# A change to a kernel

A Trainium2 kernel in raw Bass. Each change is traced through the code before it is run; then its result is given, and at the end why.

## The inputs

From the reference program:

~~~python
D_MODEL = 1024
BATCH = 1
SEQ = 512
DEPTH = 2
GRID_W = 64
Q_BLOCK = 128
ROPE_THETA = 10000.0
EPS = 1e-6
GQA_HEADS = 8
GQA_KV_HEADS = 2
GQA_GROUP = GQA_HEADS // GQA_KV_HEADS
GQA_HEAD_DIM = 64
GQA_WIDTH = GQA_HEADS * GQA_HEAD_DIM
GQA_KV_WIDTH = GQA_KV_HEADS * GQA_HEAD_DIM
MLA_HEADS = 8
MLA_Q_RANK = 256
MLA_KV_RANK = 128
MLA_NOPE_DIM = 64
MLA_ROPE_DIM = 32
MLA_V_DIM = 64
MLA_QK_DIM = MLA_NOPE_DIM + MLA_ROPE_DIM
MLA_WIDTH = MLA_HEADS * MLA_V_DIM
MIX_WIDTH = GQA_WIDTH + MLA_WIDTH
IN_SIZES = (GQA_WIDTH, GQA_KV_WIDTH, GQA_KV_WIDTH, MLA_Q_RANK, MLA_KV_RANK + MLA_ROPE_DIM)
IN_WIDTH = sum(IN_SIZES)
IN_OFFSETS = tuple(int(v) for v in np.cumsum(IN_SIZES)[:-1])
MEM_TOKENS = 256
MEM_HEADS = 4
MEM_HEAD_DIM = 128
MEM_WIDTH = MEM_HEADS * MEM_HEAD_DIM
N_EXPERTS = 16
EXPERT_FF = 512
EC_CAPACITY_FACTOR = 2
CHUNK = 64
D_MIX = D_MODEL
A_WIDTH = D_MIX // 4
A_HEADS = 4
A_HEAD_DIM = A_WIDTH // A_HEADS
A_BLOCK = 128
POOL_WINDOWS = (2, 4, 8, 16)
def setup_inputs(seed=0):
    out = dict(first_inputs(seed))
    for name, value in second_inputs(seed + 1).items():
        if name != "x":
            out[name + "_2"] = value
    return out
def setup_inputs(seed=0):
    import zlib
    import numpy as np
    out = dict(_drawn_inputs(seed))
    spreads = {}
    factors = {'ln_mem': 7.04, 'ln_mem_kv': 4.555, 'a_vnorm_g_2': 4.468, 'conv_b_2': 2.714}
    for name, (base, spread) in spreads.items():
        noise = np.random.default_rng([zlib.crc32(name.encode()), seed]).standard_normal(out[name].shape)
        drawn = base * np.exp(spread * noise) if base else spread * noise
        out[name] = __import__('jax').numpy.asarray(drawn.astype(out[name].dtype))
    for name, factor in factors.items():
        out[name] = (out[name] * factor).astype(out[name].dtype)
    return out
~~~

## The kernel

This version passes the check below. Parts that the changes do not touch are left out, as marked.

~~~python
from contextlib import ExitStack
import concourse.bass as bass
from concourse import mybir
F32 = mybir.dt.float32
F32R = mybir.dt.float32r
ALU = mybir.AluOpType
ACT = mybir.ActivationFunctionType
AX = mybir.AxisListType
EPS = 1e-6
KB = 1024
NT = 4
D = 1024
NSTAGE = 6
NW = 3
LAG = 5
NS = 39
N1 = 13
V1 = dict(ln_mix=(0, 8), ln_mem=(8, 8), ln_mem_kv=(16, 8), ln_ffn=(24, 8), qn=(32, 1), kn=(33, 1),
          mla_q=(34, 2), mla_kv=(36, 1), on=(37, 8))
NV1 = 45
V2 = dict(norm1=(0, 8), a_vnorm=(8, 2), b_scale=(10, 2), c_norm=(12, 4), norm2=(16, 8),
          conv_w=(24, 132), conv_b=(156, 44))
NV2 = 200
NV = 2 * (NV1 + NV2)
C_ID, C_RT, C_B64, C_ONE, C_IOTA, C_MH = 0, 128, 256, 258, 259, 323
NC0 = 339
NCH = 268
B0 = 16512
OX, OH, OA, OST, OWH, OWL, OT, OC = (k * KB for k in (0, 16, 48, 136, 160, 172, 184, 196))
class Signal:
    def __init__(self, sem, step=1):
        self.sem, self.step, self.n, self.val, self.strict = sem, step, 0, {}, False
    def mark(self, *keys):
        self.n += self.step
        for k in keys:
            self.val[k] = self.n
        return self.sem, self.step
    def point(self, *key):
        self.val[key] = self.n
    def at(self, *key):
        assert not self.strict or key in self.val, key
        return self.sem, self.val.get(key, 0)
    def free(self, b, n):
        return self.sem, self.val.get(("free", b, n), 0)
class Queue:
    def __init__(self, eng):
        self.eng, self.seen = eng, {}
    def wait_ge(self, sem, value):
        if self.seen.get(id(sem), 0) < value:
            self.eng.wait_ge(sem, value)
            self.seen[id(sem)] = value
class Dry:
    def same(self, *a, **k):
        return self
# ... lines 55 to 57 left out
SEQ = dict(mix=(4, 0, 1, 2, 3, 5, 6, 7), mem=(0, 1, 2, 3))
POS = {kind: {p: i for i, p in enumerate(seq)} for kind, seq in SEQ.items()}
SQ_PAST = {0: 4, 5: 1, 6: 2, 7: 3}
def place(i):
    if N1 <= i < N1 + 3:
        return NS + i - N1
    return i if i < N1 else (i - 3) % NS
class Order:
    def __init__(self):
        self.steps, self.later, self.last = [], [], []
        self.banks = [dict(i=i, held=False, since=0, n=0) for i in range(8)]
        self.turn = 0
        self.cur = self.loaded = self.split = 0
        self.limit = NCH
        self.rel = set()
        self.held = None
        self.sbank = {}
        self.rb = []
    def do(self, *step):
        self.steps.append(step)
    def take(self):
        b = min((b for b in self.banks if not b["held"]), key=lambda b: b["since"])
        b["held"] = True
        b["n"] += 1
        return b["i"], b["n"] - 1
    def drop(self, u):
        b = self.banks[u[0]]
        assert b["held"] and b["n"] - 1 == u[1]
        self.turn += 1
        b["held"], b["since"] = False, self.turn
    def tick(self):
        now, self.later = self.later, []
        for f in now:
            f()
        last, self.last = self.last, []
        for f in last:
            f()
    def flush(self):
        while self.later or self.last:
            self.tick()
    def load(self, after=None):
        i = self.loaded
        if i >= min(NCH, self.limit):
            return
        self.loaded += 1
        self.do("load", i, after)
# ... lines 104 to 117 left out
    def half_split(self, l, h):
        i = self.split
        self.do("wlo_half", l, i, h)
        if h:
            self.split += 1
            self.load()
    def low_weights(self):
        for i in self.held:
            self.do("wlo", i)
        self.held = []
    def chunk(self, ahead=2):
        i = self.cur
        self.cur += 1
        while self.split <= i + ahead:
            if not self.do_split():
                break
        assert self.split > i
        return i
    def fm(self, src, ns, N=512):
        i = self.chunk()
        u = self.take()
        self.do("fm", i, u, src, N)
        self.rel.add(i)
        if ns is not None:
            self.do("rs", ns, i, u, 128)
        return i, u
    def tm(self, src, K, ntile, out, before={}):
        us = [self.take() for _ in range(ntile)]
# ... lines 146 to 157 left out
    def feat(self, s, ntile, k):
        us = [self.take() for _ in range(4)]
        self.do("feat", s, us, ntile, k)
        for u in us:
            self.drop(u)
    def om(self, src, K, h, out, before={}):
        us = [self.take() for _ in range(4)]
        for c in range(K // 2):
            if c in before:
                before[c]()
            i = self.chunk()
            for j in range(4):
                if (c, j) in before:
                    before[c, j]()
                last = c == K // 2 - 1
                self.do("om", i, us[j], src, c, j, last, j == 3)
                if last:
                    out(4 * h + j, us[j], ("om", i, j))
            self.rel.add(i)
    def residual(self, ns):
        def go(f, u, key):
            self.do("add", (ns,), f, u, key)
            self.drop(u)
            self.prep(ns, f)
        return go
    def prep(self, ns, f):
        self.do("prep", ns, f)
        if f:
            self.do("low", ns, f - 1)
        if f == 7:
            self.do("low", ns, 7)
    def scale(self, ns, between=lambda: None):
        if ns != 6:
            u = self.take()
# ... lines 192 to 212 left out
        def third():
            two.append(self.fm(s, None))
# ... lines 215 to 219 left out
    def spread(self, l, tile, then):
        def rows():
            rb, past = self.rb.pop(0)
            self.do("rows", l, tile, rb, past)
            def turned():
                u = self.take()
                self.do("turned", l, tile, rb, u)
                self.rb.append((rb, (l, tile)))
                then(u)
            self.later.append(turned)
        self.later.append(rows)
    def attention(self, kind, l, npair, nhead, nk, step, between):
        KT = nk // 128
# ... lines 233 to 235 left out
        def scores(u):
            b = self.take()
            self.do("scores", kind, l, u, b)
            self.drop(b)
        def turn_p(u):
            b = self.take()
            self.do("turn_p", kind, l, u, b)
            self.drop(b)
        def values(p, kt):
            if kt == 0:
                ub[p] = self.take()
            self.do("values", kind, l, p, kt, ub[p])
            if kt == KT - 1:
                self.do("att_out", kind, l, p, ub[p])
                self.drop(ub[p])
                if kind == "mix":
                    self.att_sums(l, p)
        plan = {}
        for i, p in enumerate(SEQ[kind]):
            for kt in range(KT):
                plan.setdefault(per * (i + 1) - 1 + LAG + (step * kt if i < npair - 1 else kt), []).append((p, kt))
        for i in range(max(plan) + 1):
# ... lines 258 to 265 left out
            if 0 <= i - 3 < nu:
                turn_p(i - 3)
    def att_sums(self, l, p):
        g = p // 4
        def sums():
# ... lines 271 to 274 left out
            if p % 4 == 3:
                self.do("oscale", l, g, u)
                self.drop(u)
                def fin(b2):
# ... lines 279 to 281 left out
                    def fin1(j):
                        self.do("y", l, g, j, b2)
                        if g == 0 and j < 3:
                            self.later.append(lambda: fin1(j + 1))
                        elif j < 3:
                            fin1(j + 1)
                        elif g == 1:
                            self.drop(b2)
                    fin1(0)
                self.spread(l, "o%d" % g, fin)
        self.later.append(sums if p == 7 else lambda: self.later.append(lambda: self.later.append(sums)))
    def mixer(self, l):
        s = ("mix", l)
# ... lines 295 to 300 left out
        def proj(tile):
            i, u = ready.pop(0) if ready else self.fm(s, ns)
            self.do("proj", l, tile, u, i)
            self.drop(u)
        def lat(name, tiles):
            def st1():
                u = self.take()
                self.do("stat", l, name, u)
                self.drop(u)
                def fin(b2):
                    self.do("lat", l, name, b2)
                    self.drop(b2)
                self.spread(l, name, fin)
            self.later.append(st1)
# ... lines 315 to 324 left out
        def head_tile(tile):
            proj(tile)
            self.tick()
            def st1():
# ... lines 329 to 331 left out
                def st2(b2):
                    self.do("head_norm", l, tile, b2)
                    self.drop(b2)
                    def st3():
                        b3 = self.take()
                        self.do("head_rot", l, tile, b3)
                        self.drop(b3)
                        if tile in ("k", "q0"):
                            self.later.append(lambda: self.last.append(lambda: self.do("heads", l, tile)))
                    self.later.append(st3)
                self.spread(l, tile, st2)
# ... lines 343 to 351 left out
        def turn_v():
            u = self.take()
            self.do("turn_v", l, u)
            self.drop(u)
# ... lines 356 to 376 left out
        def between(n):
            j, r = divmod(n - 4, 8)
            if 0 <= j < 3 and r < 4:
                self.do(("head_hi", "head_lo")[r % 2], l, "q%d" % (j + 1), r // 2)
            if n in halves:
                self.do("whi_half", l, self.split, halves[n])
            if n - 1 in halves:
                self.half_split(l, halves[n - 1])
# ... lines 385 to 388 left out
        def rows():
            self.tick()
            self.do("mem_rows", l)
        self.om(("y", l), 8, 0, self.residual(3 * l + 1), {(0, 1): self.tick, 1: self.tick, (1, 2): rows, 3: self.flush})
        self.om(("y", l), 8, 1, self.residual(3 * l + 1),
                {c: lambda c=c: self.feat(("memkv", l), 2, 4 * c - 4) for c in (1, 2)})
    def memory(self, l):
        self.do("point", "memory", l)
# ... lines 397 to 399 left out
        def key(j):
            i, u = self.fm(("memkv", l), None, 256)
            self.do("mem_k", l, j, u, i)
            self.drop(u)
        key(0)
        key(1)
        self.scale(ns, lambda: key(2))
        key(3)
        def vout(m, u, i):
            self.do("mem_v", l, m, u, i)
            self.drop(u)
# ... lines 411 to 414 left out
        def query(j):
            i, u = self.fm(("mem", l), ns)
            self.do("mem_q", l, j, u, i)
            self.drop(u)
        def scores(d):
            u = self.take()
            self.do("mscores", l, d, u)
            self.drop(u)
        def turn_p(d):
            u = self.take()
            self.do("mturn", l, d, u)
            self.drop(u)
        def values(p):
            u = self.take()
            for kt in range(2):
                self.do("values", "mem", l, p, kt, u)
            self.do("att_out", "mem", l, p, u)
            self.drop(u)
        def share(d):
            self.do("mshare", l, d)
# ... lines 435 to 440 left out
        query(2)
        turn_p(0)
        scores(2)
        turn_p(1)
        scores(3)
        share(2)
        share(3)
        query(3)
        turn_p(2)
        scores(4)
        turn_p(3)
        scores(5)
        values(0)
        share(4)
        share(5)
        values(1)
        scores(6)
        turn_p(4)
        scores(7)
        share(6)
        turn_p(5)
        share(7)
        def both():
            values(2)
            turn_p(7)
        def last():
            values(3)
            self.do("point", "mem_done", l)
            for i in range(26, 34):
                self.do("eload", l, i, ("mem_done",))
        self.om(("mo", l), 4, 0, self.residual(3 * l + 2), {(0, 1): lambda: turn_p(6), (0, 2): both, (0, 3): last})
        self.om(("mo", l), 4, 1, self.residual(3 * l + 2))
        assert self.split == self.limit
        for j in range(NSTAGE):
            self.do("eload", l, 3 + j, ("split", self.limit - NSTAGE + j))
        self.do("point", "mem_out", l)
        for j in range(34, 38):
            self.do("eload", l, j, ("mem_out",))
    def moe(self, l):
        self.do("point", "moe", l)
        n = 192
        self.eload, self.ecur = NS + 3, 0
        def used(i):
            if place(i) >= NS:
                return
            if self.eload < n:
                self.do("eload", l, self.eload, ("chunk", i))
                self.eload += 1
            elif 3 <= place(i) < 3 + NSTAGE:
                self.limit = NCH
                self.load(("echunk", l, i))
        i, u = self.fm(("moe", l), None)
        assert self.split == self.cur == self.limit
        self.do("point", "router", l)
        u2 = self.take()
        self.do("nstat", 3 * l + 2, u2)
        self.drop(u2)
        for j in (*range(16, 22), 13, *range(38, 41)):
# ... lines 499 to 506 left out
        def xtok(k):
            for m, half in parts[:k]:
                u = self.take()
                self.do("xtok", l, m, half, u)
                self.drop(u)
                if half:
                    self.do("xstore", l, m)
            del parts[:k]
# ... lines 515 to 519 left out
        xtok(len(parts))
        self.do("xg", l)
        for j in range(14, 16):
            self.do("eload", l, j, ("stored",))
        u2 = self.take()
        self.do("topk", l, u, u2)
        self.drop(u)
        self.drop(u2)
        u2 = self.take()
        self.do("count", l, u2)
        self.drop(u2)
        def choose(j):
            self.do("select", l, j)
            u = self.take()
            self.do("gate", l, j, u)
            self.drop(u)
            if j < 2:
                self.do("fetch", l, j)
        def turn_x(j):
            for h in range(2):
                u = self.take()
                self.do("xT", l, j, h, u)
                self.drop(u)
            if 0 < j < 7:
                self.do("fetch", l, j + 1)
        def gate_up(j):
            G, U = self.take(), self.take()
            for kc in range(4):
                if kc == 1 and j == 0:
                    turn_x(0)
                if kc == 3 and 0 < j < 7:
                    tact(j - 1)
                if 0 < 4 * j + kc < 8:
                    choose(4 * j + kc)
                for o, u in enumerate((G, U)):
                    a = self.ecur
                    self.ecur += 2
                    self.do("expert1", l, j, kc, o, u, a)
                    used(a)
                    used(a + 1)
            self.do("act", l, j, G, U)
            self.drop(G)
            self.drop(U)
        def tact(j):
            u = self.take()
            self.do("tact", l, j, u)
            self.drop(u)
        def down(j, ks=(0, 1, 2, 3), hs=(0, 1)):
            if 0 in ks and 0 in hs:
                self.Y = [self.take(), self.take()]
            for k in ks:
                a = self.ecur + 2 * k
                self.do("expert2", l, j, k, hs, self.Y, a)
                if 1 in hs:
                    used(a)
                    used(a + 1)
            if 3 in ks:
                for h in hs:
                    yout(j, h)
                if 1 in hs:
                    self.ecur += 8
        def yout(j, h):
            self.do("yout", l, j, h, self.Y[h])
            self.drop(self.Y[h])
        def scatter(j, between=None):
            for f in range(8):
                if f == 5 and between:
                    between()
                u = self.take()
                self.do("scatter", l, j, f, u)
                self.do("add", ("e", l, j), f, u, ("scatter", l, j, f))
                self.drop(u)
                if j == 7:
                    self.prep(3 * l + 3, f)
        choose(0)
        u = self.take()
        self.do("gx", l, u)
        self.drop(u)
        self.do("eload", l, 41, ("fetched",))
        for j in range(7):
            gate_up(j)
            turn_x(j + 1)
            if j > 1:
                scatter(j - 2)
            if j:
                self.do("selT", l, j - 1)
            if 0 < j < 6:
                down(j - 1)
        down(5, (0, 1, 2))
        tact(6)
        down(5, (3,))
        down(6, (0, 1))
        scatter(5)
        self.do("selT", l, 6)
        down(6, (2, 3))
        gate_up(7)
        self.do("rope_load", l)
        scatter(6, lambda: tact(7))
        self.do("selT", l, 7)
        down(7, (0, 1))
        down(7, (2, 3), (0,))
        self.do_split()
        down(7, (2, 3), (1,))
        self.do_split()
        self.do("point", "experts", l)
        scatter(7)
    def mixer2(self, l):
# ... lines 627 to 634 left out
        def parts():
            for n in range(8):
                if self.yf[n] and not self.yt[n] and self.pairs > n // 2 - (n > 5):
                    self.do("part", l, n)
                    self.yt[n] = True
        def first():
            if ready:
                return ready.pop(0)
            i, u = self.fm(s, None)
            self.do("rs", ns, i, u, 128)
            return i, u
# ... lines 646 to 651 left out
                def gate_rows():
                    for m in range(NT):
                        u = self.take()
                        self.do("g_rows", l, m, u)
                        self.drop(u)
                    def gate_mix():
                        for j in range(2):
                            u = self.take()
                            self.do("g_mix", l, j, u)
                            self.drop(u)
                    self.later.append(gate_mix)
                self.later.append(gate_rows)
            self.later.append(gate_stat)
        def means(j):
            self.do("means", l, j)
            def blend():
                u = self.take()
                self.do("blend", l, j, u)
                self.drop(u)
                self.yf[2 + j] = True
                if j == 0:
                    self.later.append(lambda: means(1))
            self.later.append(blend)
        def intra(p, keys, then):
            for j in keys:
                for h in (2 * p, 2 * p + 1):
                    u = self.take()
                    self.do("intra", l, h, j, u)
                    self.drop(u)
            self.later.append(then)
        def pair(p):
            intra(p, (0, 1), lambda: intra(p, (2, 3), lambda: values(p)))
        def values(p):
            self.pairs = p + 1
# ... lines 686 to 692 left out
                def spreads():
                    u = self.take()
                    self.do("r_stat", l, p, u)
                    self.drop(u)
                    def scaled(b2):
                        self.do("r_scaled", l, p, b2)
                        self.drop(b2)
                        self.yf[4 + p] = True
                        parts()
                    self.spread(l, "r%d" % p, scaled)
# ... lines 703 to 708 left out
        for j in range(2):
# ... lines 710 to 715 left out
            else:
                self.later.append(lambda: means(0))
        def vout(m, u, i):
            self.do("V2", l, m, u, i)
            self.drop(u)
        def between(c):
            if l == 0:
                self.do("lnf", 2 * c)
                self.do("lnf", 2 * c + 1)
            self.tick()
        self.tm(s, 8, NT, vout, {c: lambda c=c: between(c) for c in range(4)})
        for n in range(8):
            i, u = self.fm(s, ns)
# ... lines 729 to 731 left out
            def turn(n=n):
                u = self.take()
                self.do("rot2", l, n, u)
                self.drop(u)
                if n % 2:
                    self.later.append(lambda: pair(n // 2))
            self.later.append(turn)
        for n in range(6):
# ... lines 740 to 748 left out
        parts()
        def last():
            self.flush()
            parts()
        self.om(("y2", l), 8, 0, self.residual(7 + 2 * l), {1: self.tick, 2: self.tick, 3: last})
        assert not self.later and all(self.yt)
        self.om(("y2", l), 8, 1, self.residual(7 + 2 * l))
    def ffn(self, l):
        s = ("ffn", l)
# ... lines 758 to 762 left out
        for n in range(len(tiles) + 4):
# ... lines 764 to 775 left out
            self.low_weights()
            if n >= 3 and n % 2:
                j = (n - 3) // 2
                if j < 22:
# ... lines 780 to 785 left out
        if l == 0:
            self.om(("inner", l), 22, 0, self.residual(8))
            self.om(("inner", l), 22, 1, self.residual(8))
            return
        def turn(m):
            for half in range(2):
                u = self.take()
                self.do("xt", m, half, u)
                self.drop(u)
        self.do("fg_load", l)
        def close(h):
            def go(m, u, i):
                self.do("close", m, h, u, i)
                self.drop(u)
                if h and m:
                    self.do("point", "closing", m - 1)
                    self.do("final", m - 1)
            return go
        self.tm(("inner", l), 22, NT, close(0), {2 * m + 2: lambda m=m: turn(m) for m in range(NT)})
        self.tm(("inner", l), 22, NT, close(1))
        self.do("point", "closing", NT - 1)
        self.do("final", NT - 1)
    def whole(self):
        self.load()
        self.do("start")
        for _ in range(NSTAGE - 1):
            self.load()
        self.do("start2")
        self.do_split()
        us = [self.take() for _ in range(8)]
        self.do("x_turn", us)
        for f, u in enumerate(us):
            self.do("x_copy", f, u)
            self.drop(u)
# ... lines 820 to 834 left out
def acts_of(hi, lo, n):
    return [(hi[:, k, :], lo[:, k, :]) for k in range(n)]
def f(ap):
    return ap.bitcast(F32)
class Layout:
    def __init__(self, nc, ps, dram):
        self.ps, self.dram = ps, dram
        n = [0]
        def at(name, off, shape, dt=F32):
            n[0] += 1
            return nc.alloc_sbuf_tensor_at(f"{name}_{n[0]}", shape, dt, offset=B0 + off)
        def A(name, off, shape, dt=F32):
            return at(name, OA + off, shape, dt)
        def T(name, off, shape, dt=F32):
            return at(name, OT + off, shape, dt)
# ... lines 850 to 912 left out
        PT = [A(f"PT{i}", (60, 68, 34, 52)[i] * KB, [128, 4, 512]) for i in range(4)]
# ... lines 914 to 926 left out
        self.xin = at("xin", OH, [128, 8, 128])
# ... lines 928 to 934 left out
        self.Sel = T("Sel", 4 * KB, [128, 4, 256], F32R)
# ... lines 936 to 945 left out
        xg = [T("xg0", 0, [128, 2, 256]), T("xg1", 8 * KB, [128, 2, 256])]
        self.xg = [xg[m // 2][:, m % 2, :] for m in range(NT)]
# ... lines 948 to 993 left out
    def pair(self, kind, l, p, h):
        if kind == "mem":
            return ([(self.qT[:, p, :], self.kT[:, p, :])], lambda kt: self.mV[:, kt, 128 * p:128 * p + 128],
                    128 ** -0.5)
        if p < 4:
            q, j = self.qs[2 * p + h], p // 2
            return ([(q, self.kh[j][:, :]), (q, self.kl[j][:, :])], lambda kt: self.vg[:, kt, 64 * j:64 * j + 64],
                    64 ** -0.5)
        j = 2 * (p - 4) + h
        return [(self.mq[:, j, :], self.mk[:, j, :])], lambda kt: self.vm[:, kt, 64 * j:64 * j + 64], 96 ** -0.5
# ... lines 1004 to 1017 left out
SLOT = dict(c0=0, c1=1, ckv=2, k=3, q0=4, q1=0, q2=1, q3=2)
STAT = dict(cq=(("c0", "c1"), 16, 1, 1.0 / 256), ck=(("ckv",), 20, 1, 1.0 / 128), k=(("k",), 24, 2, 1.0 / 64))
STAT |= {f"q{j}": ((f"q{j}",), 32 + 8 * j, 2, 1.0 / 64) for j in range(4)}
COL = {n: s[1:3] for n, s in STAT.items()} | {"o0": (16, 1), "o1": (20, 1)} | {f"r{p}": (32, 2) for p in range(4)}
NHEAD = dict(mix=2, mem=1)
NKEY = dict(mix=512, mem=256)
VEC0 = {"mix": "ln_mix", "memkv": "ln_mem_kv", "mem": "ln_mem", "moe": "ln_ffn"}
SRC = {0: ("mix", 0), 1: ("mem", 0), 2: ("moe", 0), 3: ("mix", 1), 4: ("mem", 1), 5: ("moe", 1), 6: ("mix2", 0),
       7: ("ffn", 0), 8: ("mix2", 1), 9: ("ffn", 1)}
ROWS = {ns: 8 if ns == 6 else 0 for ns in range(10)}
def gain(M, s, l, k):
    if (s, l) == ("mix2", 0):
        return M.lng1[:, k:k + 1]
    if s in VEC0:
        c = l * NV1 + V1[VEC0[s]][0] + k
    else:
        c = 2 * NV1 + l * NV2 + V2[{"mix2": "norm1", "ffn": "norm2"}[s]][0] + k
    return M.vecs[:, c:c + 1]
def vec1(M, l, n, k=0):
    c = l * NV1 + V1[n][0] + k
    return M.vecs[:, c:c + 1]
def vec2(M, l, n, k=0):
    c = 2 * NV1 + l * NV2 + V2[n][0] + k
    return M.vecs[:, c:c + 1]
def all_before(q, S, *point):
    q.wait_ge(*S.pe.at("point", *point))
    q.wait_ge(*S.act.at("point", *point))
    q.wait_ge(*S.dve.at("point", *point))
    q.wait_ge(*S.pool.at("point", *point))
def pe_program(eng, S, M, steps):
    q, pe = Queue(eng), eng
    def claim(u):
        b, n = u
        if n:
            q.wait_ge(*S.act.free(b, n - 1))
            q.wait_ge(*S.dve.free(b, n - 1))
        return M.ps[b]
    def warm(o, n):
        for _ in range(n):
            pe.matmul(o[:, 0:128], M.ident, M.ident, start=True, stop=True)
    def operand(src, k):
        s, l = src
        q.wait_ge(*S.act.at("hi", src, k))
        if s == "y" and k < 4:
            q.wait_ge(*S.pool.at("lo", src, k))
        else:
            q.wait_ge(*S.dve.at("lo", src, k))
        return M.acts[src][k]
    q.wait_ge(*S.c0.at("c0"))
    for name, *a in steps:
# ... lines 1068 to 1130 left out
        elif name == "fm":
# ... lines 1132 to 1142 left out
            t.then_inc(*S.pe.mark(("w", i), ("fm", i)))
        elif name == "om":
            i, u, src, c, j, last, lastj = a
            q.wait_ge(*S.whi.at("w", i))
            q.wait_ge(*S.wlo.at("w", i))
# ... lines 1148 to 1150 left out
            for kk in range(2):
                r = slice(kk * 512 + 128 * j, kk * 512 + 128 * j + 128)
                h, lo = M.whi[i % NW][:, r], M.wlo[i % NW][:, r]
                ah, al = operand(src, 2 * c + kk)
                pe.matmul(o, h, ah, start=c == 0 and kk == 0, stop=False)
                pe.matmul(o, lo, ah, start=False, stop=False)
                t = pe.matmul(o, h, al, start=False, stop=last and kk == 1)
            if last and lastj:
                t.then_inc(*S.pe.mark(("om", i, j), ("w", i)))
            elif last:
                t.then_inc(*S.pe.mark(("om", i, j)))
            elif lastj:
                t.then_inc(*S.pe.mark(("w", i)))
        elif name == "tm":
            i, u, src, c, m, last, lastm = a
            q.wait_ge(*S.whi.at("w", i))
            q.wait_ge(*S.wlo.at("w", i))
# ... lines 1168 to 1170 left out
            for kk in range(2):
                h, lo = (w[i % NW][:, kk * 512:(kk + 1) * 512] for w in (M.whi, M.wlo))
                ah, al = (y[:, m * 128:(m + 1) * 128] for y in operand(src, 2 * c + kk))
                pe.matmul(o, ah, h, start=c == 0 and kk == 0, stop=False)
                pe.matmul(o, ah, lo, start=False, stop=False)
                t = pe.matmul(o, al, h, start=False, stop=last and kk == 1)
            if last and lastm:
                t.then_inc(*S.pe.mark(("tm", i, m), ("w", i)))
            elif last:
                t.then_inc(*S.pe.mark(("tm", i, m)))
            elif lastm:
                t.then_inc(*S.pe.mark(("w", i)))
        elif name == "stat":
# ... lines 1184 to 1186 left out
            for m in range(NT):
                for i, x in enumerate(tiles):
                    q.wait_ge(*S.act.at("proj", l, x))
                    t = pe.matmul(o[:, m * n:(m + 1) * n], M.sq[SLOT[x]][:, m * 128:(m + 1) * 128],
# ... lines 1191 to 1213 left out
        elif name == "mq":
            l, h, u, i0, i1 = a
            o = claim(u)[:, :]
            for k, i in enumerate((i0, i1)):
                q.wait_ge(*S.whi.at("w", i))
                q.wait_ge(*S.wlo.at("w", i))
# ... lines 1220 to 1248 left out
        elif name == "scores":
# ... lines 1250 to 1260 left out
            else:
# ... lines 1262 to 1266 left out
                q.wait_ge(*S.mk[p - 4].at("mk", l))
            for i, (x, k) in enumerate(terms):
                t = pe.matmul(o, x[:, qt * 128:(qt + 1) * 128], k, start=i == 0, stop=i == len(terms) - 1)
            t.then_inc(*S.pe.mark(("scores", kind, l, n)))
        elif name == "turn_p":
            kind, l, n, u = a
            o = claim(u)
            Pr = M.Pr[kind][n % 4]
            q.wait_ge(*S.dve.at("share", kind, l, n))
            for kt in range(NKEY[kind] // 128):
                t = pe.transpose(o[:, kt * 128:(kt + 1) * 128], Pr[:, kt * 128:(kt + 1) * 128], M.ident)
            t.then_inc(*S.pe.mark(("turn_p", kind, l, n)))
        elif name == "mscores":
            l, d, u = a
# ... lines 1281 to 1297 left out
        elif name == "values":
            kind, l, p, kt, u = a
            nh, KT = NHEAD[kind], NKEY[kind] // 128
            PT = M.PT[kind]
# ... lines 1302 to 1317 left out
        elif name == "osum":
# ... lines 1319 to 1323 left out
            for m in range(NT):
                t = pe.matmul(M.ps[u[0]][:, m:m + 1], x[:, m * 128:(m + 1) * 128], M.one, start=p % 4 == 0 and m == 0,
                              stop=p % 4 == 3 and m == 3, skip_group_check=True)
            t.then_inc(*S.pe.mark(("osum", l, p)))
        elif name == "lg_turn":
# ... lines 1329 to 1360 left out
                t = pe.matmul(o[:, 16 * m:64], M.ones[:, :], mask[:, 0:64 - 16 * m], start=False, stop=m == NT - 1,
                              skip_group_check=True)
            t.then_inc(*S.pe.mark(("count", l)))
        elif name == "xtok":
            l, m, half, u = a
            o = claim(u)
            for i in range(4):
                q.wait_ge(*S.dve.at("x", 3 * l + 2, 4 * half + i))
                t = pe.transpose(o[:, i * 128:(i + 1) * 128], M.x[:, 4 * half + i, m * 128:(m + 1) * 128], M.ident)
            t.then_inc(*S.pe.mark(("xtok", l, m, half)))
        elif name == "xt":
            m, half, u = a
            o = claim(u)
            for i in range(4):
                q.wait_ge(*S.dve.at("x", 9, 4 * half + i))
                t = pe.transpose(o[:, i * 128:(i + 1) * 128], M.x[:, 4 * half + i, m * 128:(m + 1) * 128], M.ident)
            t.then_inc(*S.pe.mark(("xt", m, half)))
        elif name == "gate":
            l, j, u = a
            o = claim(u)
            q.wait_ge(*S.dve.at("affr", l))
            r = slice(j % 2 * 128, j % 2 * 128 + 128)
            for m in range(NT):
                q.wait_ge(*S.dve.at("select", l, j, m))
                t = pe.matmul(o[:, 0:8], M.Sel[:, m, r], M.affr[:, m, j, :], start=m == 0, stop=m == NT - 1)
            t.then_inc(*S.pe.mark(("gate", l, j)))
        elif name == "gx":
            l, u = a
            o = claim(u)
            for k in range(2):
                c = slice(k * 128, k * 128 + 128)
                for m in range(NT):
                    q.wait_ge(*S.act.at("xg", l, m))
                    q.wait_ge(*S.dve.at("select", l, 0, m))
                    t = pe.matmul(o[:, c], M.xg[m][:, c], f(M.Sel[:, m, 0:128]), start=m == 0, stop=m == NT - 1)
                t.then_inc(*S.pe.mark(("gx", l, k)))
        elif name == "xT":
            l, j, h, u = a
            o = claim(u)
            q.wait_ge(*S.xr.at("xr", l, j))
            for i in range(2 if j == 0 and h == 0 else 0, 4):
                c = (4 * h + i) * 128
                t = pe.transpose(o[:, i * 128:(i + 1) * 128], M.xr[:, c:c + 128], M.ident)
            t.then_inc(*S.pe.mark(("xT", l, j, h)))
        elif name == "expert1":
            l, j, kc, half, u, c = a
            if kc == 0:
                claim(u)
            w = []
            for e in range(2):
                q.wait_ge(*S.slot[place(c + e)].at("e", l, c + e))
                w.append(M.slots[l][place(c + e)])
            if j == 0 and kc == 0:
                q.wait_ge(*S.act.at("gx", l))
            else:
                q.wait_ge(*S.act.at("xin", l, j, kc // 2))
            for kk in range(2):
                k = 2 * kc + kk
                for e in range(2):
                    r = slice(64 * e, 64 * e + 64)
                    t = pe.matmul(M.ps[u[0]][r, :], M.xin[:, k, r], w[e][:, kk * 512:(kk + 1) * 512],
                                  start=k == 0, stop=k == 7)
            t.then_inc(*S.pe.mark(("e", l, c), ("e", l, c + 1), ("gu", l, j, half)))
# ... lines 1424 to 1528 left out
def act_program(eng, S, M, steps):
    q, ac = Queue(eng), eng
    def copy(o, i, *keys, f=ACT.Copy, **kw):
        return ac.activation(o, i, f, **kw).then_inc(*S.act.mark(*keys))
    for name, *a in steps:
# ... lines 1534 to 1568 left out
        elif name == "feat":
            (s, l), us, ntile, k0 = a
            N = ntile * 128
            q.wait_ge(*S.pe.at("point", "attended", l))
            q.wait_ge(*S.dve.at("point", "attended", l))
            q.wait_ge(*S.pool.at("point", "attended", l))
            for k, u in enumerate(us, k0):
                q.wait_ge(*S.pe.at("feat", s, l, k))
                copy(M.acts[s, l][k][0][:, 0:N], M.ps[u[0]][:, 0:N], ("hi", (s, l), k), scale=gain(M, s, l, k))
# ... lines 1578 to 1598 left out
        elif name == "lat":
            l, t, u = a
            for i, tile in enumerate(STAT[t][0]):
                q.wait_ge(*S.dve.at("lat", l, t, i))
                hi = (M.cqh if t == "cq" else M.ckh)[:, i, :]
# ... lines 1604 to 1646 left out
        elif name == "scores":
# ... lines 1648 to 1652 left out
            if n >= 4:
                q.wait_ge(*S.pe.at("turn_p", kind, l, n - 4))
            elif kind == "mix" and n == 2:
                q.wait_ge(*S.dve.at("krope", l))
            nk = NKEY[kind]
            copy(M.Pr[kind][n % 4][:, :], M.ps[u[0]][:, 0:nk], ("exp", kind, l, n), ("free",) + u, f=ACT.Exp,
                 bias=M.st[:, c + 1:c + 2], scale=scale, accum_out=M.st[:, c + 2:c + 3])
        elif name == "turn_p":
            kind, l, n, u = a
            g, qt, KT = n // NT, n % NT, NKEY[kind] // 128
            PT = M.PT[kind]
            q.wait_ge(*S.pe.at("turn_p", kind, l, n))
            if g >= len(PT):
                q.wait_ge(*S.pe.at("values", kind, l, SEQ[kind][(g - len(PT)) // NHEAD[kind]]))
            elif kind == "mix" and g == 2:
                q.wait_ge(*S.pe.at("point", "latent", l))
                q.wait_ge(*S.pool.at("point", "latent", l))
# ... lines 1670 to 1691 left out
        elif name == "att_out":
            kind, l, p, u = a
            q.wait_ge(*S.pe.at("values", kind, l, p))
            if kind == "mem":
                q.wait_ge(*S.pe.at("point", "memory", l))
                copy(M.moh[:, p, :], M.ps[u[0]][:, :], ("hi", ("mo", l), p))
                continue
            copy(M.oT[:, POS["mix"][p], :], M.ps[u[0]][:, :], ("oT", l, p))
# ... lines 1700 to 1737 left out
            l, u, i = a
            q.wait_ge(*S.pe.at("fm", i))
            copy(M.lgT[:, :], M.ps[u[0]][0:16, :], ("lgT", l), ("free",) + u)
        elif name == "exp":
            l, = a
            q.wait_ge(*S.dve.at("lg", l))
            copy(M.lg[:, :, :], M.lg[:, :, :], ("exp", l), f=ACT.Exp)
        elif name == "xtok":
            l, m, half, u = a
            q.wait_ge(*S.pe.at("xtok", l, m, half))
            q.wait_ge(*S.pe.at("point", "router", l))
            all_before(q, S, "moe", l)
            o = M.xtk[:, m, half * 512:half * 512 + 512].rearrange("p (c k r) -> p c k r", c=2, k=2)
            x = M.ps[u[0]][:, :].rearrange("p (c r k) -> p c k r", c=2, k=2)
            copy(o, x, ("xtok", l, m, half), ("free",) + u)
        elif name == "xstore":
            l, m = a
            for h in range(2):
                q.wait_ge(*S.act.at("xtok", l, m, h))
            ac.dma_start(M.dram["xrow"][l][m * 128:(m + 1) * 128, :], M.xtk[:, m, :]).then_inc(*S.xrow[m].mark(("xrow", l)))
        elif name == "xg":
            l, = a
            q.wait_ge(*S.pe.at("nstat", 3 * l + 2))
            for m in range(NT):
                q.wait_ge(*S.act.at("xtok", l, m, 0))
                copy(M.xg[m], M.xtk[:, m, 0:256], ("xg", l, m))
        elif name == "gx":
            l, u = a
            q.wait_ge(*S.xrow[0].at("xrow", l))
            q.wait_ge(*S.gperm.at("gperm"))
            for k in range(2):
                q.wait_ge(*S.pe.at("gx", l, 1))
                copy(M.xin[:, k, :], M.ps[u[0]][:, k * 128:(k + 1) * 128], *((("gx", l), ("free",) + u) if k else ()),
                     scale=M.gperm[:, 8 * l + k:8 * l + k + 1])
        elif name == "xT":
            l, j, h, u = a
            q.wait_ge(*S.pe.at("xT", l, j, h))
            if j:
                q.wait_ge(*S.pe.at("gu", l, j - 1, 1))
            q.wait_ge(*S.gperm.at("gperm"))
            for i in range(2 if j == 0 and h == 0 else 0, 4):
                k = 4 * h + i
                copy(M.xin[:, k, :], M.ps[u[0]][:, i * 128:(i + 1) * 128],
                     *((("xin", l, j, h), ("free",) + u) if i == 3 else ()), scale=M.gperm[:, 8 * l + k:8 * l + k + 1])
        elif name == "act":
            l, j, G, U = a
            q.wait_ge(*S.pe.at("gu", l, j, 0))
            if j:
                q.wait_ge(*S.dve.at("hact", l, j - 1))
            q.wait_ge(*S.dve.at("gate", l, j))
            copy(M.th[:, :], M.ps[G[0]][:, :], ("th", l, j), f=ACT.Tanh, scale=M.st[:, 168 + j:169 + j])
        elif name == "tact":
            l, j, u = a
            q.wait_ge(*S.pe.at("tact", l, j))
            if j == 6:
                q.wait_ge(*S.pe.at("xT", l, 7, 1))
            elif j:
                q.wait_ge(*S.pe.at("down", l, j - 1))
            copy(M.eT[j][:, :, :], M.ps[u[0]][:, :].rearrange("p (a s) -> p a s", a=4), ("eT", l, j), ("free",) + u)
        elif name == "yout":
# ... lines 1798 to 1892 left out
def pool_program(eng, S, M, steps):
    q, gp = Queue(eng), eng
    def after_own():
        if S.pool.n:
            q.wait_ge(S.pool.sem, S.pool.n)
    def power(o, n, *keys):
        after_own()
        gp.tensor_tensor(o, o, M.mhalf[:, 0:n], ALU.pow).then_inc(*S.pool.mark(*keys))
    def row_scale(ns, m):
        o = M.st[:, 8 + m:9 + m]
        q.wait_ge(*S.act.at("ss", ns, m, 0))
        q.wait_ge(*S.act.at("ss", ns, m, 1))
        after_own()
        gp.tensor_scalar(o, M.st[:, m:m + 1], EPS, M.st[:, 4 + m:5 + m], ALU.add, ALU.add).then_inc(*S.pool.mark())
        power(o, 1, ("scale", ns, m))
    q.wait_ge(*S.c0.at("c0"))
    q.wait_ge(*S.vec.at("vec"))
    for name, *a in steps:
# ... lines 1911 to 1914 left out
        elif name == "prep":
            ns, k = a
            if ns == 6 or k == 0 or k == 7 and SRC[ns][0] == "moe":
                continue
            q.wait_ge(*S.act.at("nsq", ns, k))
# ... lines 1920 to 1969 left out
        elif name == "fetch":
# ... lines 1971 to 1974 left out
            if j:
                q.wait_ge(*S.pe.at("xT", l, j - 1, 1))
            q.wait_ge(*S.act.at("xg", l, NT - 1))
            gp.indirect_dma_start(M.xr[:, :], None, M.dram["xrow"][l][:, :],
                                  bass.IndirectOffsetOnAxis(M.idx[:, j:j + 1], 0)).then_inc(
# ... lines 1980 to 1998 left out
def sp_program(eng, S, M, steps):
    q, sp = Queue(eng), eng
    for name, *a in steps:
# ... lines 2002 to 2012 left out
        elif name == "start2":
            for i, t in enumerate((M.cosg, M.sing, M.mcs)):
                sp.dma_start(t[:, :], M.dram["rope1"][i]).then_inc(*S.rope.mark(("rope", 0)))
            sp.dma_start(M.lng[:, :], M.dram["fing"][0, 0:1, :].rearrange("a (k p) -> p (a k)", p=128),
# ... lines 2017 to 2045 left out
        elif name == "eload":
# ... lines 2047 to 2049 left out
            elif after[0] == "fetched":
                q.wait_ge(*S.pe.at("gx", l, 1))
                q.wait_ge(*S.xr.at("xr", l, 0))
            elif after[0] == "stored":
                q.wait_ge(*S.act.at("xg", l, NT - 1))
                for m in range(NT):
                    q.wait_ge(*S.xrow[m].at("xrow", l))
# ... lines 2057 to 2095 left out
def dve_program(eng, S, M, steps):
    q, ve = Queue(eng), eng
    def tt(o, a, b, op, *keys):
        ve.tensor_tensor(o, a, b, op).then_inc(*S.dve.mark(*keys))
    def stt(o, a, s, b, op0, op1, *keys):
        ve.scalar_tensor_tensor(out=o, in0=a, scalar=s, in1=b, op0=op0, op1=op1).then_inc(*S.dve.mark(*keys))
    def ts(o, a, s1, op0, *keys, s2=None, op1=None):
        if op1 is None:
            ve.tensor_scalar(o, a, s1, None, op0).then_inc(*S.dve.mark(*keys))
        else:
            ve.tensor_scalar(o, a, s1, s2, op0, op1).then_inc(*S.dve.mark(*keys))
    def after_own():
        q.wait_ge(S.dve.sem, S.dve.n)
    def share(kind, l, n):
        c = 64 + 4 * (n % 8)
        q.wait_ge(*S.dve.at("rc", kind, l, n))
        P = M.Pr[kind][n % 4][:, :]
        ts(P, P, M.st[:, c + 3:c + 4], ALU.mult, ("share", kind, l, n))
    def total(kind, l, n):
        c = 64 + 4 * (n % 8)
        q.wait_ge(*S.act.at("exp", kind, l, n))
        ve.reciprocal(M.st[:, c + 3:c + 4], M.st[:, c + 2:c + 3]).then_inc(*S.dve.mark(("rc", kind, l, n)))
    def mshare(l, d):
        c = 64 + 8 * (d % 4)
        q.wait_ge(*S.act.at("mexp", l, d))
        ve.reciprocal(M.st[:, c + 6:c + 8], M.st[:, c + 4:c + 6]).then_inc(*S.dve.mark())
        after_own()
        for i in range(2):
            P = M.Pr["mem"][d % 2][:, i, :]
            ts(P, P, M.st[:, c + 6 + i:c + 7 + i], ALU.mult, ("mshare", l, d))
    q.wait_ge(*S.c0.at("c0"))
    q.wait_ge(*S.vec.at("vec"))
    for name, *a in steps:
# ... lines 2129 to 2197 left out
        elif name == "feat":
            (s, l), us, ntile, k0 = a
            N = ntile * 128
# ... lines 2201 to 2350 left out
        elif name == "att_out":
            kind, l, p, u = a
            if kind == "mem":
                q.wait_ge(*S.act.at("hi", ("mo", l), p))
                tt(M.mol[:, p, :], M.ps[u[0]][:, :], f(M.moh[:, p, :]), ALU.subtract, ("lo", ("mo", l), p), ("free",) + u)
        elif name == "y":
# ... lines 2357 to 2465 left out
            ve.tensor_reduce(h, o[:, 4:6], AX.X, ALU.add).then_inc(*S.dve.mark(("free",) + u))
# ... lines 2467 to 2519 left out
        elif name == "means":
            l, j = a
            X, w, c = M.xb[j], M.ps2[0], M.ps2[1]
            W = slice(16, 528)
# ... lines 2524 to 2559 left out
        elif name == "intra":
            l, h, j, u = a
            W = 512 - 128 * j
# ... lines 2563 to 2637 left out
def build(nc, x_in, mem_in, wpk, wg, wu, wd, vecs_in, c0_in, rope1_in, rope2_in, dtab_in, pool_in, sgu_in,
          fing_in, out):
    with ExitStack() as ctx:
        sems = []
        def signal(name, step=1):
            s = Signal(ctx.enter_context(nc.semaphore(name)), step)
            sems.append(s)
            return s
        S = Semaphores(signal)
        ps = [ctx.enter_context(nc.psum_tensor(f"ps{i}", [128, 512], F32)) for i in range(8)]
        M = Layout(nc, ps, dict(x=x_in, mem=mem_in, wpk=wpk, wg=wg, wu=wu, wd=wd, vecs=vecs_in, c0=c0_in, rope1=rope1_in,
                                rope2=rope2_in, dtab=dtab_in, pool=pool_in, sgu=sgu_in, fing=fing_in, out=out,
                                xrow=[nc.dram_tensor(f"xrow{l}", (512, D), F32, kind="Internal").ap() for l in range(2)]))
# ... lines 2651 to 2658 left out
        def _(e):
            pe_program(e, S, M, steps)
        @block.scalar
        def _(e):
            act_program(e, S, M, steps)
        @block.vector
        def _(e):
            dve_program(e, S, M, steps)
        @block.gpsimd
        def _(e):
            pool_program(e, S, M, steps)
        @block.sync
        def _(e):
            sp_program(e, S, M, steps)
# ... lines 2673 to 2689 left out
def _consts(np):
    c0 = np.zeros((128, NC0), np.float32)
    c0[:, C_ID:C_ID + 128] = np.eye(128)
    R = np.zeros((128, 128), np.float32)
# ... lines 2694 to 2704 left out
    def axial(rot):
        ad = rot // 2
        inv = (np.float32(10000.0) ** (-np.arange(0, ad, 2, dtype=np.float32) / np.float32(ad))).astype(np.float32)
        row, col = (t // 64).astype(np.float32), (t % 64).astype(np.float32)
        return np.concatenate([row[:, None] * inv, col[:, None] * inv], axis=1).astype(np.float32)
    rope1 = np.zeros((3, 128, 512), np.float32)
    a = axial(64).T
    rope1[0] = np.tile(np.cos(a), (4, 1))
    rope1[1] = np.tile(np.sin(a), (4, 1))
    a = axial(32).T
    rope1[2, 64:96] = np.tile(np.cos(a), (2, 1))
# ... lines 2716 to 2719 left out
    rope2 = np.stack([np.tile(np.cos(a), (4, 1)), np.tile(np.sin(a), (4, 1))]).astype(np.float32)
# ... lines 2721 to 2733 left out
def kernel(**inputs):
# ... lines 2735 to 2738 left out
    I = {k: np.asarray(v) for k, v in inputs.items()}
    def fmc(w):
        return w.reshape(-1, 128, w.shape[1]).transpose(1, 0, 2).reshape(128, -1)
    def tmc(w):
        return [fmc(w[256 * c:256 * c + 256, 512 * h:512 * h + 512]) for h in range(w.shape[1] // 512)
                for c in range(w.shape[0] // 256)]
    def cols(w, *ns):
        return [fmc(w[:, n:n + 128]) for n in ns]
# ... lines 2747 to 2776 left out
    def vec(a):
        vs.append(a.reshape(-1, 128).T)
# ... lines 2779 to 2807 left out
    for name, a in order.items():
        a = np.ascontiguousarray(a)
        arrays[f"in_{name}"] = a
        args.append(nc.dram_tensor(f"in_{name}", a.shape, _mybir.dt.from_np(a.dtype), kind="ExternalInput").ap())
    args.append(nc.dram_tensor("out_0", (512, 1024), F32, kind="ExternalOutput").ap())
# ... lines 2813 to 2816 left out
~~~

## The check

Each version is built for the chip and then run in the instruction-level simulator with its race detector on. The run must end, and the outputs must be finite and agree with the reference within bounds. A version can fail by a data race, a semaphore race, a deadlock, NaN or inf, wrong values, a read of memory that it has not written, or a refusal by the build. The simulator fills memory that was never written with NaN and refuses most reads of bytes that still belong to an earlier tile. The race detector takes semaphore waits and drains, with what follows from them, as order. Queue order serves between TensorE's matmuls and transposes, except in the row-tile case below; on another engine it does not order a compute instruction's write after an earlier compute instruction's read, whatever the distance. It also counts as data races, when nothing orders them, two engines on one PSUM bank and 32-partition quadrant, reads included; two matmuls from different row tiles of one tiling mode into one bank and quadrant; and two Pool instructions in which different Q7 cores both read or both write the same 16 partitions, the cores being counted from each operand's start partition. A wait on an engine's compute instruction covers its earlier compute instructions. Most reads of SBUF or PSUM bytes last written under another tensor's name are refused, padding included.

## Change 1, to the kernel above

~~~diff
--- before.py
+++ after.py
@@ -468,7 +468,7 @@
             self.do("point", "mem_done", l)
             for i in range(26, 34):
                 self.do("eload", l, i, ("mem_done",))
-        self.om(("mo", l), 4, 0, self.residual(3 * l + 2), {(0, 1): lambda: turn_p(6), (0, 2): both, (0, 3): last})
+        self.om(("mo", l), 4, 0, self.residual(3 * l + 2), {(0, 2): lambda: turn_p(6), (0, 3): both, (1, 1): last})
         self.om(("mo", l), 4, 1, self.residual(3 * l + 2))
         assert self.split == self.limit
         for j in range(NSTAGE):
@@ -545,12 +545,12 @@
         def gate_up(j):
             G, U = self.take(), self.take()
             for kc in range(4):
-                if kc == 1 and j == 0:
-                    turn_x(0)
                 if kc == 3 and 0 < j < 7:
                     tact(j - 1)
                 if 0 < 4 * j + kc < 8:
                     choose(4 * j + kc)
+                if kc == 1 and j == 0:
+                    turn_x(0)
                 for o, u in enumerate((G, U)):
                     a = self.ecur
                     self.ecur += 2
@@ -592,9 +592,10 @@
                 if j == 7:
                     self.prep(3 * l + 3, f)
         choose(0)
-        u = self.take()
-        self.do("gx", l, u)
-        self.drop(u)
+        us = [self.take() for _ in range(2)]
+        self.do("gx", l, us)
+        for u in us:
+            self.drop(u)
         self.do("eload", l, 41, ("fetched",))
         for j in range(7):
             gate_up(j)
@@ -1385,14 +1386,14 @@
                 t = pe.matmul(o[:, 0:8], M.Sel[:, m, r], M.affr[:, m, j, :], start=m == 0, stop=m == NT - 1)
             t.then_inc(*S.pe.mark(("gate", l, j)))
         elif name == "gx":
-            l, u = a
-            o = claim(u)
-            for k in range(2):
+            l, us = a
+            for k, u in enumerate(us):
+                o = claim(u)
                 c = slice(k * 128, k * 128 + 128)
                 for m in range(NT):
                     q.wait_ge(*S.act.at("xg", l, m))
                     q.wait_ge(*S.dve.at("select", l, 0, m))
-                    t = pe.matmul(o[:, c], M.xg[m][:, c], f(M.Sel[:, m, 0:128]), start=m == 0, stop=m == NT - 1)
+                    t = pe.matmul(o[:, 0:128], M.xg[m][:, c], f(M.Sel[:, m, 0:128]), start=m == 0, stop=m == NT - 1)
                 t.then_inc(*S.pe.mark(("gx", l, k)))
         elif name == "xT":
             l, j, h, u = a
@@ -1762,12 +1763,12 @@
                 q.wait_ge(*S.act.at("xtok", l, m, 0))
                 copy(M.xg[m], M.xtk[:, m, 0:256], ("xg", l, m))
         elif name == "gx":
-            l, u = a
+            l, us = a
             q.wait_ge(*S.xrow[0].at("xrow", l))
             q.wait_ge(*S.gperm.at("gperm"))
-            for k in range(2):
-                q.wait_ge(*S.pe.at("gx", l, 1))
-                copy(M.xin[:, k, :], M.ps[u[0]][:, k * 128:(k + 1) * 128], *((("gx", l), ("free",) + u) if k else ()),
+            for k, u in enumerate(us):
+                q.wait_ge(*S.pe.at("gx", l, k))
+                copy(M.xin[:, k, :], M.ps[u[0]][:, 0:128], *((("gx", l),) if k else ()), ("free",) + u,
                      scale=M.gperm[:, 8 * l + k:8 * l + k + 1])
         elif name == "xT":
             l, j, h, u = a
~~~

### Trace

1. Hunks in order.
 - `memory`: the `before` keys of the first `self.om(("mo", l), 4, 0, ...)` move: `turn_p(6)` from (0,1) to (0,2), `both` from (0,2) to (0,3), `last` from (0,3) to (1,1). This touches the order of the PE, ACT and DVE steps for `moh`/`mol`, the `mturn`/`values` banks, and the `eload` steps 26 to 33.
 - `gate_up`: at j = 0, kc = 1, `turn_x(0)` now comes after `choose(1)`.
 - `moe`: `gx` takes two PSUM banks instead of one.
 - PE `gx`: product k goes to columns 0:128 of its own bank.
 - ACT `gx`: copy k reads bank k after `("gx", l, k)`, and each copy marks its own `free`.

2. The `om` loop with the new keys. K = 4, so `for c in range(K // 2)` gives c = 0, 1, each with j = 0..3. Before each product `if (c, j) in before: before[c, j]()` runs, then `self.do("om", ...)`. The integer keys 0 and 1 are absent from the dictionary, so only tuples fire. The emitted order of the relevant steps is:
 - om(0,0), om(0,1), `mturn` 6, om(0,2)
 - `both`: `values` 2 (kt 0, 1), `att_out` 2, `mturn` 7; then om(0,3)
 - om(1,0)
 - `last`: `values` 3 (kt 0, 1), `att_out` 3, `point` mem_done, eloads 26..33; then om(1,1), om(1,2), om(1,3).
 In the old text `last` sat before om(0,3), so `values` 3 preceded every product with c = 1.

3. What each product reads. PE's `om` branch runs `for kk in range(2)` and calls `operand(src, 2 * c + kk)`. For c = 0 the tiles are 0 and 1, for c = 1 they are 2 and 3. `values(0)` and `values(1)` are emitted well before the `om`, so the four c = 0 products have their operands. `values(2)` is emitted ahead of om(0,3), so tile 2 is in time. Tile 3 is wanted first by om(1,0), whose step precedes `values(3)`.

4. Question: does om(1,0) truly wait on tile 3, or does it just read whatever is there? In `operand`, `q.wait_ge(*S.act.at("hi", src, k))` with src = ("mo", l), k = 3, and then `q.wait_ge(*S.dve.at("lo", src, k))`, since s is "mo" and not "y". The key `("hi", ("mo", l), p)` is marked by ACT's `att_out`: `copy(M.moh[:, p, :], M.ps[u[0]][:, :], ("hi", ("mo", l), p))`. That copy stands after `q.wait_ge(*S.pe.at("values", kind, l, p))` with p = 3. No other printed line marks this key, and l is part of it, so an earlier layer cannot satisfy it.

5. Could `at` return 0 and so make the wait empty? `at` returns `self.val.get(key, 0)`. `pe_program` stands first among the engine blocks, and its waits name ACT and DVE marks that are made later. The `Dry` class, the `strict` flag and its assertion `key in self.val` indicate that values are collected before the emitting run. The lines that run that collection are left out. The kernel before the change depends on these same forward lookups for every PE wait on ACT, such as the `xg` wait in `gx`, so the looked-up values have to be the real ones.

6. The circle in full for l = 0:
 - PE stands in om(1,0), at the latest in kk = 1, waiting for ACT's count for `hi` of tile 3.
 - ACT makes that mark only in `att_out` 3, which waits for PE's count for `values` 3.
 - PE's `values` 3 comes after om(1,0) in the same `steps` list, and `pe_program` writes its waits into one instruction stream in that order. A wait holds the stream, so the later instructions are not issued. The reorder that the Trainium skill's TensorE page allows is only LDWEIGHTS pulled ahead of matmuls, with matmuls in program order.
 - These two semaphore counts only rise through completed instructions here, so PE's count stays below `values` 3, and ACT's stays below tile 3.
 DVE's `lo` of tile 3 in turn waits on the ACT mark. None of the three engines gets past these waits, whatever the schedule.

7. Are all eight banks at issue too, so that something else fails earlier? `om` holds four, `turn_p(6)`, `values(2)`, `turn_p(7)` and `values(3)` each take one and drop it, so at most five are held and `take` finds a free bank. No assertion of `Order` is met. The work before om(1,0) keeps its waits: `mturn` 6 and 7 still follow `share(6)` and `share(7)` and still precede `values(3)`, while `values(2)` still comes before `turn_p(7)` inside `both`. Nothing printed here races.

8. `gate_up` reordering. At j = 0, kc = 1 the steps become select 1, gate 1, fetch 1, xT(0,0), xT(0,1), expert1. Pool's fetch 1 waits `("xT", l, 0, 1)` before overwriting `M.xr`. PE's xT(0) waits only for `("xr", l, 0)`, and gate 1 for DVE's select and `affr`. No PE step up to xT(0,1) waits on fetch 1, so that part has no circle. expert1 with kc = 1 waits `("xin", l, 0, 0)`, still emitted beforehand.

9. `gx` in two banks. At that point the router's bank and the `topk` and `count` banks are dropped, and `choose(0)` drops its gate bank, so `take` has room. PE claims each u, writes [128, 128] at columns 0:128 with `start` at m = 0, and marks `("gx", l, 0)` and `("gx", l, 1)`. ACT reads bank 0 after mark 0 while PE may write the other bank: different banks, no collision. Each copy marks `("free",) + u`, and the k = 1 copy also marks `("gx", l)`, which expert1 waits for. The tuple unpacking for k = 0 gives just the `free` key. The `fetched` load's wait on `("gx", l, 1)` keeps its key. These hunks close.

10. Weighing. The bank split of `gx` and the later `turn_x(0)` hold up. The move of `last` to (1,1) puts the producer of `mo` tile 3 behind its first consumer on PE, and the wait that guards the tile turns this into a circle between PE and ACT in the first layer's memory block, on every schedule and ahead of any `moe` step. The forecast is that the run never gets past om(1,0): a deadlock.

Verdict before the run: it deadlocks (chance of passing: 2 in 100).

### Result

The version deadlocked.

~~~text
DeadlockException: Deadlock detected!
simulate(): machine quiescent with 19 timeline(s) still parked — deadlock:
  core 0 I-12708: parked on SemWait { wait: SyncWait { sync_type: semaphore, id: 102, ant_name: Some("dve_done"), wait_mode: sem_ge_imm, wait_value: Some(444), wait_reg: None }, receive_overhead_ns: 8 }
  core 0 I-16076: parked on SemWait { wait: SyncWait { sync_type: semaphore, id: 100, ant_name: Some("pe_done"), wait_mode: sem_ge_imm, wait_value: Some(260), wait_reg: None }, receive_overhead_ns: 7 }
[cut]
~~~

## Trying a fix

Step 6 found it: "quiescent with 19 timeline(s) still parked". The cut message shows waits on dve_done 444 and pe_done 260 but not their engines. `last` must precede om(1,0); key 1 keeps it after om(0,3).

~~~diff
--- before.py
+++ after.py
@@ -469,5 +469,5 @@
             for i in range(26, 34):
                 self.do("eload", l, i, ("mem_done",))
-        self.om(("mo", l), 4, 0, self.residual(3 * l + 2), {(0, 2): lambda: turn_p(6), (0, 3): both, (1, 1): last})
+        self.om(("mo", l), 4, 0, self.residual(3 * l + 2), {(0, 2): lambda: turn_p(6), (0, 3): both, 1: last})
         self.om(("mo", l), 4, 1, self.residual(3 * l + 2))
         assert self.split == self.limit
~~~

Key 1 runs `last` after om(0,3) and before `self.chunk()` for c = 1, so `values` 3 precedes om(1,0) on PE and tile 3 can arrive. Four `om` banks plus one leave room. The remaining risk is a fault in the `moe` hunks that the deadlock hid: fetch 1 now stands before xT(0), and `gx` uses two banks. Their printed waits form no circle, so a pass is likely. Chance of passing: 87 in 100.

The patched version passed the check.

The run confirms the patch: values 3 now precedes om(1,0), so the fault is cured with no line that states a wait edited. The patched version was not run on a chip. The move to (1,1) is trimmed to just before c = 1, which is still later than the (0,3) of the kernel before the change. No other printed place needs mending. The `gx` and `gate_up` hunks ran only with the rest, so neither is proven alone.

## Why change 1 failed

The deciding rule comes from the code: each engine's stream issues its waits in step order, so a PE step that a tile needs has to precede the tile's first consumer on PE. Before the change, `last` at (0,3) kept `values` 3 ahead of all c = 1 products. On a chip the same waits would never be met, a hang (not run).

The trace in hindsight. The forecast was right. Step 6 decided it, resting on steps 2 to 4, which hold. In step 8, PE's xT(0) does not wait only for `("xr", l, 0)`: `claim(u)` also waits for its bank to be free, and gate 1 has the same `claim(u)`. Step 5 rested on left-out lines and an inference: the dry run that fills `Signal.val` is not printed, and the deadlock fits its conclusion that the waits carry real counts. The result does not name the waiting engines, so the circle's members come from the code. The conclusions of steps 8 and 9 are borne out by the patched version as far as one run of all hunks together can: it keeps the `gate_up` and `gx` edits and passed.

To carry over. When a step is moved later, list the waits that need it, directly or through other engines, and check that it still precedes each of those waits that its own engine's stream issues.
